# A change to a kernel

A Trainium2 kernel in raw Bass. Each change is traced through the code before it is run; then its result is given, and at the end why.

## The inputs

From the reference program:

~~~python
D_MODEL = 1024
BATCH = 1
SEQ = 256
DEPTH = 1
GRID_W = 64
CTX_LEN = 256
N_HEADS = 16
Q_RANK = 256
KV_RANK = 128
NOPE_DIM = 64
ROPE_DIM = 32
V_DIM = 64
ROPE_THETA = 10000.0
Q_BLOCK = 128
ATTN_SCALE = (NOPE_DIM + ROPE_DIM) ** -0.5
CONV_CH = D_MODEL
CONV_WIDTH = 31
CONV_HALF = CONV_WIDTH // 2
P_HEADS = 8
N_KEYS = 128
N_EXPERTS = N_KEYS * N_KEYS
P_DK = 256
P_TOPK = 16
P_CHUNK = 128
EPS = 1e-6
OFF_Q = 0
OFF_KV = Q_RANK
OFF_CONV = Q_RANK + KV_RANK + ROPE_DIM
OFF_GATE = OFF_CONV + 2 * CONV_CH
N_IN = OFF_GATE + 2 * D_MODEL
CHUNK = 64
QBLOCK = 128
SB_HEADS = 8
SB_HEAD_DIM = 64
SB_WIDTH = SB_HEADS * SB_HEAD_DIM
HG_HEADS = 8
HG_KDIM = 64
HG_VDIM = 64
HG_WIDTH = HG_HEADS * HG_KDIM
HG_VWIDTH = HG_HEADS * HG_VDIM
N_BRANCHES = 2
N_GROUPS = 4
EXPERTS_PER_GROUP = 4
N_EXPERTS_2 = N_GROUPS * EXPERTS_PER_GROUP
TOP_K_INNER = 2
D_EXPERT = 512
IN_COLS = 3 * SB_WIDTH + 2 * HG_WIDTH + 2 * HG_VWIDTH + N_BRANCHES * D_MODEL
_drawn_inputs = setup_inputs
def setup_inputs(seed=0):
    out = dict(first_inputs(seed))
    for name, value in second_inputs(seed + 1).items():
        if name != "x":
            out[name + "_2"] = value
    return out
def setup_inputs(seed=0):
    import zlib
    import numpy as np
    out = dict(_drawn_inputs(seed))
    spreads = {}
    factors = {'q_norm_g': 8.0,
     'kv_norm_g': 3.707,
     'conv_b': 2.738,
     'conv_ln_g': 2.699,
     'conv_ln_b': 5.574,
     'ln1_g_2': 3.234,
     'hg_norm_g_2': 15.208,
     'hg_lb_logits_2': 6.24,
     'b_router_expert_2': 59.312,
     'final_g_2': 7.487,
     'ln2_g_2': 8.0,
     'b_router_group_2': 8.0}
    for name, (base, spread) in spreads.items():
        noise = np.random.default_rng([zlib.crc32(name.encode()), seed]).standard_normal(out[name].shape)
        drawn = base * np.exp(spread * noise) if base else spread * noise
        out[name] = __import__('jax').numpy.asarray(drawn.astype(out[name].dtype))
    for name, factor in factors.items():
        out[name] = (out[name] * factor).astype(out[name].dtype)
    return out
~~~

## The kernel

This version passes the check below. Parts that the changes do not touch are left out, as marked.

~~~python
from contextlib import ExitStack
import numpy as np
import concourse.bass as bass
from concourse import mybir
F32 = mybir.dt.float32
I32 = mybir.dt.int32
U32 = mybir.dt.uint32
ALU = mybir.AluOpType
ACT = mybir.ActivationFunctionType
AX = mybir.AxisListType
P = 128
D = 1024
T = 256
TT = T // P
K = D // P
EPS = 1e-6
SLOT = 4096
RING = 3
GRID_W = 64
HEADS, NOPE, ROPE, VD = 16, 64, 32, 64
Q_RANK, KV_RANK = 256, 128
ATTN_SCALE = (NOPE + ROPE) ** -0.5
# ... lines 23 to 28 stand in the diff
NEXP = GROUPS * PER_GROUP
PAIRS = NEXP // 2
SEAT = 64
ROUNDS = T // SEAT
# ... lines 33 to 38 left out
                  ("hg_g", 4), ("lb0", 4), ("lb1", 4), ("ln2_g", K), ("final_g2", K)):
    VEC[_name] = (_at, _n)
    _at += _n
# ... lines 42 to 48 stand in the diff
STATS = ["x", "ctx", "q", "kv", "mean", "var", "x1", "x2", "xb", "hg0", "hg1", "x3", "x4"]
def attention_order():
    n_units = HEADS * TT
# ... lines 52 to 67 left out
def tile_plan():
    readers, first = [], {}
# ... lines 70 to 85 left out
    at = {}
# ... lines 87 to 108 left out
def build(nc, w, out):
    readers, TILE, ATT = tile_plan()
    order = attention_order()
    with ExitStack() as ctx:
        def sb(name, shape, dt=F32):
            return ctx.enter_context(nc.sbuf_tensor(name, shape, dt))
        def sem(name):
            return ctx.enter_context(nc.semaphore(name))
        ring = [sb(f"ring{i}", [P, SLOT]) for i in range(RING)]
        xT = sb("xT", [P, K, T])
        hT = sb("hT", [P, K, T])
# ... lines 120 to 123 left out
        pick = sb("pick", [P, 3, T])
# ... lines 125 to 131 left out
        psD = [ctx.enter_context(nc.psum_tensor(f"psD{i}", [P, 512], F32)) for i in range(4)]
        psY = ctx.enter_context(nc.psum_tensor("psY", [P, 2048], F32))
        ident, ones, iota = cst[:, 0:128], cst[:, 128:256], cst[:, 256:384]
# ... lines 135 to 138 left out
        def ar(at, *shape):
            n = int(np.prod(shape))
            v = arena[:, at:at + n]
            if len(shape) == 2:
                v = v.rearrange("p (a b) -> p a b", a=shape[0])
            if len(shape) == 3:
                v = v.rearrange("p (a b c) -> p a b c", a=shape[0], b=shape[1])
            return v
# ... lines 147 to 152 left out
        qT, kT, V = ar(14336, HEADS, T), ar(18432, HEADS, 2 * T), ar(26624, 4, D)
# ... lines 154 to 157 left out
        attnT = ar(4096, K, T)
        ypad, cacc, csig = ar(6144, 2, 288), ar(6720, 2, T), ar(7232, 3, T)
        krope = ar(3072, 2 * T)
# ... lines 161 to 184 stand in the diff
        cst2 = ar(896, 3, P)
        tri_lt, tri_gt, blk64 = cst2[:, 0, :], cst2[:, 1, :], cst2[:, 2, :]
        reset = ar(1280, 1024)
# ... lines 188 to 218 left out
        w_loaded = [sem(f"w_loaded{i}") for i in range(RING)]
        w_used = sem("w_used")
# ... lines 221 to 223 left out
        tile_free = {"act": sem("tile_free_act"), "dve": sem("tile_free_dve")}
# ... lines 225 to 243 left out
        x_ready = sem("x_ready")
        qp_ready, sc_ready = sem("qp_ready"), sem("sc_ready")
        dmax_ready, gexp_ready, idx_ready = sem("dmax_ready"), sem("gexp_ready"), sem("idx_ready")
# ... lines 247 to 252 stand in the diff
        lb_exp, lb_ready = sem("lb_exp"), sem("lb_ready")
        dl_ready, el_ready, xl_ready = sem("dl_ready"), sem("el_ready"), sem("xl_ready")
        zabs, sp_ready, nk_ready, arg_ready, a_exp, a_masked = (
# ... lines 256 to 268 left out
        PEER0, MOE0 = STREAM["peer"], STREAM["moe"]
        @block.sync
        def _(sp):
            def load(idx, src, n=SLOT):
                if idx >= RING:
                    sp.wait_ge(w_used, idx - RING + 1)
                sp.dma_start(ring[idx % RING][:, 0:n], src).then_inc(w_loaded[idx % RING], 16)
            for i in range(4):
                load(STREAM["mod1"] + i, w["w_mod"][i])
            for i in range(5):
                load(STREAM["w_in"] + i, w["w_in"][i])
            for i in range(4):
                load(STREAM["gate_mod2"] + 3 * i, w["w_in"][5 + i])
                for j in range(2):
                    load(STREAM["gate_mod2"] + 3 * i + 1 + j, w["w_mod"][4 + 2 * i + j])
            load(STREAM["w_uq"], w["w_uq"])
            load(STREAM["w_ukv"], w["w_ukv"], 2048)
            for i in range(4):
                load(STREAM["merge"] + i, w["w_o" if i % 2 == 0 else "w_pw"][i // 2])
            for i in range(2):
                load(STREAM["w_out"] + i, w["w_out"][i])
# ... lines 290 to 302 stand in the diff
            load(STREAM["branch2"] + 1, w["w_bhg"])
            for i in range(2):
                load(STREAM["w_out2"] + i, w["w_out2"][i])
            used = (2, 2, 4, 4, 5, 6)
            def expert_load(j, src):
                sp.dma_start(mslot[j][:, 0:SLOT], src).then_inc(m_loaded[j], 16)
            for j in range(3):
                sp.wait_ge(w_used, MOE0 + j - RING + 1)
                expert_load(j, w["experts"][j])
            sp.wait_ge(x_ready, 25)
            for j in range(3, 6):
                expert_load(j, w["experts"][j])
            sp.wait_ge(rounds_ready, 1)
            turns = sp.value_load(rounds[0:1, 1:2], min_val=PAIRS, max_val=PAIRS * ROUNDS)
            with sp.Fori(1, turns) as n:
                for j in range(6):
                    sp.wait_ge(m_used, n * 6 + (used[j] - 6))
                    expert_load(j, w["experts"][bass.ds(n % PAIRS * 6 + j, 1)].rearrange("a p n -> (a p) n"))
            sp.wait_ge(out_ready, K)
            sp.dma_start(out, hT[:].rearrange("p k t -> p (k t)")).then_inc(stored, 16)
            sp.wait_ge(stored, 16)
        @block.tensor
        def _(pe):
            def use(idx):
                pe.wait_ge(w_loaded[idx % RING], 16 * (idx // RING + 1))
                return ring[idx % RING]
            def tile(n):
                if n >= 4:
                    who = readers[n - 4]
                    pe.wait_ge(tile_free[who], readers[:n - 3].count(who))
                return psD[n % 4]
            def group(dst, pairs, frees=0):
                for i, (a, b) in enumerate(pairs):
                    last = nc.tensor.matmul(dst, a, b, start=(i == 0), stop=(i == len(pairs) - 1))
                    if i == 0 and frees:
                        last.then_inc(w_used, frees)
                return last
            def stat(name, lhs, parts, n=T, frees=0):
# ... lines 341 to 343 left out
                group(aux(i % 2)[:, 0:n], [(lhs, x) for x in parts], frees).then_inc(stat_ready, 1)
# ... lines 345 to 351 left out
            def modulation(b, idx, frees):
# ... lines 353 to 356 left out
                for k in range(K):
                    at = 32 * (k % 4)
                    last = nc.tensor.matmul(ps[at:at + 2, :], cS[:, k, :], wt[:, k * 512:(k + 1) * 512],
                                            start=k < 4, stop=k >= 4)
                    if k == 0 and frees:
                        last.then_inc(w_used, frees)
                last.then_inc(mparts_ready, 1)
            def modulation_sums(n, b):
                ps = tile(n)
                for i in range(2):
                    pe.wait_ge(mparts_copied, b + i + 1)
                    for f in range(4):
                        at = 8 * i + 2 * f
# ... lines 370 to 373 left out
            def pair(n, wt, f, src, frees=0):
                ps = tile(n)
                group(ps[:, 0:T], proj(wt, f, src), frees)
                group(ps[:, T:2 * T], proj(wt, f + 1, src)).then_inc(tile_ready, 1)
# ... lines 378 to 399 left out
            for i in range(4):
                at = STREAM["gate_mod2"] + 3 * i
# ... lines 402 to 411 left out
            for m in range(8):
                ps = tile(TILE["q"] + m)
                group(ps[:, 0:T], proj(wt, 2 * m, cqn, 2048, 2), 1 if m == 0 else 0)
                group(ps[:, T:2 * T], proj(wt, 2 * m + 1, cqn, 2048, 2)).then_inc(tile_ready, 1)
            wt = use(STREAM["w_ukv"])
            pe.wait_ge(qkv_norm_ready, 3)
            for h in range(HEADS):
                ps = tile(TILE["k"] + h)
                group(ps[0:NOPE, :], [(wt[:, h * NOPE:(h + 1) * NOPE], ckvn)]).then_inc(tile_ready, 1)
            for n in range(8):
                ps = tile(TILE["v"] + n)
                group(ps[:, :], [(ckvn[:, (n // 2) * P:(n // 2 + 1) * P],
                                  wt[:, D + (n % 2) * 512:D + (n % 2 + 1) * 512])]).then_inc(tile_ready, 1)
# ... lines 425 to 432 left out
            for kind, n in order:
                if kind == "S":
                    h, t = divmod(n, TT)
                    ps = tile(ATT[kind, n])
                    group(ps[:, :], [(qT[0:96, h, t * P:(t + 1) * P], kT[0:96, h, :])]).then_inc(tile_ready, 1)
# ... lines 438 to 453 left out
            for m in range(8):
                wa = use(STREAM["merge"] + 2 * (m // 4))
                ps = tile(TILE["merge"] + m)
                group(ps[:, 0:T], proj(wa, m % 4, attnT), 2 if m == 4 else 0)
                wc = use(STREAM["merge"] + 2 * (m // 4) + 1)
                group(ps[:, T:2 * T], proj(wc, m % 4, convz)).then_inc(tile_ready, 1)
# ... lines 460 to 466 left out
            for m in range(8):
                wt = use(STREAM["w_pq"] + m // 2)
                pair(TILE["pq"] + m, wt, 2 * (m % 2), hT, 1 - m % 2)
            wt = use(STREAM["keys"])
            pe.wait_ge(qp_ready, 8)
            for n in range(8):
                t, g = divmod(n, 4)
                ps = tile(TILE["scores"] + n)
                for j in range(4):
                    hp = 4 * g + j
                    last = group(ps[:, j * P:(j + 1) * P],
# ... lines 478 to 483 stand in the diff
                for j in range(3):
# ... lines 485 to 496 stand in the diff
                    last.then_inc(gb_done, 1)
            def expert_u(wt, half, bank, frees):
                group(psD[bank][:, 0:T], [(wt[:, half * D + k * P:half * D + (k + 1) * P], hT[:, k, :])
                                          for k in range(K)], frees).then_inc(u_done, 1)
            def expert_v(wt, half, buf):
                for m in range(K):
                    last = nc.tensor.matmul(psY[:, m * T:(m + 1) * T],
# ... lines 504 to 514 stand in the diff
                        pe.wait_ge(w_loaded[nxt % RING], it * 16 + 16 * (nxt // RING + 1))
                    pe.wait_ge(gelu_done, it * 6 + (c + 2))
# ... lines 517 to 526 stand in the diff
            stat("x2", ones, chunks(sq2), frees=1)
            pe.wait_ge(sq_ready, 8)
            stat("xb", ones, chunks(sq2))
            pe.wait_ge(h_ready, 3)
            for m in range(4):
                wt = use(STREAM["w_in2"] + m // 2)
                pair(TILE["qks"] + m, wt, 2 * (m % 2), hT, 1 if m == 2 else 0)
            def by_token(n, wt, t, frees):
                ps = tile(n)
                group(ps[:, :], [(hT[:, k, t * P:(t + 1) * P], wt[:, k * 512:(k + 1) * 512]) for k in range(K)],
# ... lines 537 to 542 left out
            for kind, n in second_order():
# ... lines 544 to 550 left out
                elif kind == "z":
# ... lines 552 to 554 left out
                    group(ps[:, T:3 * P], [(ks[lo:lo + SBD, hp, P:T], qs[lo:lo + SBD, hp, P:T])]).then_inc(tile_ready, 1)
# ... lines 556 to 563 left out
            at = TILE["hglev"]
# ... lines 565 to 602 left out
            pe.wait_ge(tile_free["dve"], readers[:TILE["hglev"] + 34].count("dve"))
# ... lines 604 to 611 left out
            for m in range(8):
                ps = tile(TILE["merge2"] + m)
                group(ps[:, 0:T], proj(wa, m, ysb, D, 4), 1 if m == 0 else 0)
                group(ps[:, T:2 * T], proj(wc, m, ohg, D, 4)).then_inc(tile_ready, 1)
# ... lines 616 to 664 left out
            turns = pe.value_load(rounds[0:1, 1:2], min_val=PAIRS, max_val=PAIRS * ROUNDS)
# ... lines 666 to 710 left out
        def _(act):
# ... lines 712 to 716 left out
            def fn(dst, src, f, **kw):
                return nc.scalar.activation(dst, src, f, **kw)
            def flat(a):
                return a.rearrange("p a t -> p (a t)")
# ... lines 721 to 744 left out
            def modulation_parts(b):
                act.wait_ge(mparts_ready, b + 1)
                fn(mparts[:, b % 2, :], aux(2 + b % 2), ACT.Copy).then_inc(mparts_copied, 1)
            def modulation_out(n, b):
                ps = take(n)
                fn(flat(mod[:, 4 * b:4 * b + 8, :]), ps[:, 0:16], ACT.Copy).then_inc(tile_free["act"], 1)
# ... lines 751 to 755 left out
            fn(flat(cq), ps[:, :], ACT.Copy).then_inc(tile_free["act"], 1)
            for i in range(2):
# ... lines 758 to 760 left out
                fn(krope[64:hi, i * T:(i + 1) * T], ps[64:hi, T:2 * T], ACT.Copy).then_inc(tile_free["act"], 1)
# ... lines 762 to 773 left out
            for i in range(4):
                for m, n in ((2 * i, f"gate{i}"), (2 * i + 1, f"gate{i}b")):
                    ps = take(TILE[n])
                    fn(flat(gates[:, 2 * m:2 * m + 2, :]), ps[:, :], ACT.Sigmoid).then_inc(tile_free["act"], 1)
# ... lines 778 to 782 left out
            for h in range(HEADS):
                ps = take(TILE["k"] + h)
                fn(kT[0:NOPE, h, :], ps[0:NOPE, :], ACT.Copy).then_inc(tile_free["act"], 1)
            act.wait_ge(tile_free["act"], readers[:TILE["k"] + HEADS].count("act"))
            act.sem_inc(k_ready, HEADS)
            for n in range(8):
                ps = take(TILE["v"] + n)
                fn(V[:, n // 2, (n % 2) * 512:(n % 2 + 1) * 512], ps[:, :], ACT.Copy).then_inc(tile_free["act"], 1)
            act.wait_ge(tile_free["act"], readers[:TILE["v"] + 8].count("act"))
            act.sem_inc(v_ready, 8)
# ... lines 793 to 800 left out
            def turned(n):
# ... lines 802 to 805 left out
                fn(PT[:, h % 2, :, t * P:(t + 1) * P], aux(2 + n % 2).rearrange("p (j q) -> p j q", j=4),
                   ACT.Copy).then_inc(pt_copied, 1)
            n_units = HEADS * TT
            for n in range(n_units + 1):
                if n < n_units:
# ... lines 811 to 817 left out
                    act.sem_inc(tile_free["act"], 1)
# ... lines 819 to 821 left out
            square(flat(sq), xT[:].rearrange("p a b -> p (a b)"))
            root()
            for m in range(8):
                ps = take(TILE["pq"] + m)
                fn(flat(qpT[:, 2 * m:2 * m + 2, :]), ps[:, :], ACT.Copy).then_inc(tile_free["act"], 1)
            act.wait_ge(tile_free["act"], readers[:TILE["pq"] + 8].count("act"))
            act.sem_inc(qp_ready, 8)
            for n in range(8):
                t, g = divmod(n, 4)
                ps = take(TILE["scores"] + n)
                fn(sc[:, t, 4 * g:4 * g + 4, :].rearrange("p a b -> p (a b)"), ps[:, :],
# ... lines 833 to 838 stand in the diff
                fn(g, g, ACT.Exp).then_inc(gexp_ready, 1)
# ... lines 840 to 853 stand in the diff
                    fn(gel[:, j, :], psD[j][:, 0:T], ACT.Gelu).then_inc(gelu_done, 1)
            act.wait_ge(x_ready, 16)
            act.dma_start(arena[:, 0:896], w["lmask"].bitcast(F32)).then_inc(in_cst2, 16)
            act.dma_start(arena[:, 896:1280], w["cst2"]).then_inc(in_cst2, 16)
            act.dma_start(reset, w["reset"]).then_inc(in_cst2, 16)
            square(flat(sq2), xT[:].rearrange("p a b -> p (a b)"))
# ... lines 860 to 866 left out
            for m in range(4):
                ps = take(TILE["qks"] + m)
                dst = (qs if m < 2 else ks)[:, 2 * (m % 2):2 * (m % 2) + 2, :]
                fn(flat(dst), ps[:, :], ACT.Copy, scale=SBD ** -0.5 if m < 2 else 1.0).then_inc(tile_free["act"], 1)
            act.wait_ge(tile_free["act"], readers[:TILE["qks"] + 4].count("act"))
            act.sem_inc(blk2["qks"], 4)
            for t in range(TT):
                ps = take(TILE["vs"] + t)
                fn(vs[:, t, :], ps[:, :], ACT.Copy).then_inc(tile_free["act"], 1)
            places = [(d, i) for d in (qh, fh, ih, gh) for i in range(2)]
            for kind, n in second_order():
                i = TILE[f"{kind}{n}"]
                if kind == "p":
# ... lines 880 to 887 left out
                    fn(dst, ps[:, :], ACT.Copy).then_inc(tile_free["act"], 1)
                elif kind == "z":
# ... lines 890 to 895 left out
                    fn(z[:, 1, :], z[:, 1, :], ACT.Ln, bias=1.0).then_inc(sp_ready, 1)
# ... lines 897 to 899 left out
            act.wait_ge(tile_free["act"], readers[:TILE["hglev"]].count("act"))
            fn(flat(fh), flat(fh), ACT.Sigmoid).then_inc(blk2["sig"], 1)
            fn(flat(gates2), flat(gates2), ACT.Sigmoid).then_inc(blk2["gates"], 1)
            fn(flat(qh), flat(qh), ACT.Silu).then_inc(blk2["qh"], 1)
            fn(flat(gh), flat(gh), ACT.Silu).then_inc(blk2["gh"], 1)
            act.sem_inc(blk2["ih"], 2)
            act.wait_ge(f_ready, 1)
            fn(flat(lf), flat(fh), ACT.Ln).then_inc(lf_ready, 1)
            for level in range(1, 9):
                act.wait_ge(dl_ready, level)
                fn(flat(El), flat(Dl), ACT.Exp).then_inc(el_ready, 1)
            for hp in range(4):
                ps = take(TILE["osb"] + hp)
                fn(ysb[:, hp, :], ps[:, 0:T], ACT.Copy).then_inc(tile_free["act"], 1)
            for hp in range(4):
                ps = take(TILE["ohg"] + hp)
                fn(ohg[:, hp, :], ps[:, 0:T], ACT.Copy).then_inc(tile_free["act"], 1)
            act.wait_ge(tile_free["act"], readers[:TILE["ohg"] + 4].count("act"))
            act.sem_inc(osb_ready, 4)
# ... lines 919 to 923 left out
            act.dma_start(b_router, w["b_router"].broadcast_to([P, 20])).then_inc(in_router, 16)
# ... lines 925 to 927 left out
            for n in range(4):
                ps = take(TILE["hrow"] + n)
                fn(hrow[:, n // 2, (n % 2) * 512:(n % 2 + 1) * 512], ps[:, :], ACT.Copy).then_inc(tile_free["act"], 1)
# ... lines 931 to 935 left out
            turns = act.value_load(rounds[0:1, 1:2], min_val=PAIRS, max_val=PAIRS * ROUNDS)
            def seated_out(half, count):
                act.wait_ge(seated_done, count)
                fn(flat(seated[:, 4 * half:4 * half + 4, :]), psD[0][:, :], ACT.Copy).then_inc(seated_ready, 1)
            seated_out(0, 1)
            seated_out(1, 2)
            with act.Fori(0, turns) as n:
                for side, bank in ((0, 1), (1, 3)):
                    act.wait_ge(gu_done, n * 2 + (side + 1))
                    fn(sgl[64:128, side, :], psD[bank][0:64, :], ACT.Silu).then_inc(silu_done, 1)
                seated_out(0, n * 2 + 3)
                act.wait_ge(hidT_done, n + 1)
                fn(flat(hidT), psD[2][:, :], ACT.Copy).then_inc(hidT_ready, 1)
                seated_out(1, n * 2 + 4)
                for side, bank in ((0, 1), (1, 3)):
                    act.wait_ge(down_done, n * 2 + (side + 1))
                    fn(yrow[64 * side:64 * (side + 1), 0:512], psD[bank][0:64, :], ACT.Copy).then_inc(yrow_act, 1)
# ... lines 953 to 956 left out
        def _(pool):
            pool.wait_ge(rstd_ready, 2)
            r = wk(512, T).rearrange("p (a t) -> p a t", a=1).broadcast_to([P, K, T])
# ... lines 960 to 964 left out
                                               mod[:, k, 1:2], ALU.mult, ALU.add)
            last.then_inc(ctx_norm_ready, 1)
            pool.wait_ge(krope_ready, 1)
# ... lines 968 to 973 stand in the diff
            def seq(ins):
                step[0] += 1
                ins.then_inc(dve_step, 1)
# ... lines 977 to 981 left out
            def take(n):
                dve.wait_ge(tile_ready, n + 1)
                return psD[n % 4]
            tt, ts, stt = nc.vector.tensor_tensor, nc.vector.tensor_scalar, nc.vector.scalar_tensor_tensor
            def flat(a):
                return a.rearrange("p a t -> p (a t)")
# ... lines 988 to 990 left out
            def inverse(name, dim, n=T):
# ... lines 992 to 995 left out
                ts(wk(0, n), aux(i % 2)[:, 0:n], 1.0 / dim, EPS, ALU.mult, ALU.add).then_inc(stat_used, 1)
# ... lines 997 to 1002 left out
            nc.vector.memset(psY[:, 1024:2048], 0.0).then_inc(mparts_zero, 1)
# ... lines 1004 to 1022 left out
            for m in range(K):
# ... lines 1024 to 1028 left out
                dve.sem_inc(glu_used, 1)
# ... lines 1030 to 1049 left out
            dve.wait_ge(tile_free["act"], readers[:TILE["mod2_3"] + 1].count("act"))
# ... lines 1051 to 1063 left out
            ts(wk(0, T), aux(STATS.index("mean") % 2)[:, 0:T], 1.0 / D, None, ALU.mult).then_inc(stat_used, 1)
            dve.wait_ge(stat_used, STATS.index("mean") + 1)
            tt(convz, convz, over(wk(0, T), K), ALU.subtract).then_inc(convc_ready, 1)
# ... lines 1067 to 1076 left out
            for n in range(n_units + 1):
                if n < n_units:
                    ps = take(ATT["S", n])
                    seq(nc.vector.tensor_reduce(row_max[:, n:n + 1], ps[:, :], AX.X, ALU.max))
                    ts(row_bias[:, n:n + 1], row_max[:, n:n + 1], -ATTN_SCALE, None, ALU.mult).then_inc(nbias, 1)
                if n:
# ... lines 1083 to 1085 left out
                    ts(Pb[:, i % 2, :], Pb[:, i % 2, :], row_inv[:, i:i + 1], None, ALU.mult).then_inc(p_ready, 1)
# ... lines 1087 to 1091 left out
            def merge(first, g, pairs, dst):
                for m in range(8):
                    ps = take(first + m).rearrange("p (a t) -> p a t", a=2)
                    tt(pairs[:, m % 2], ps, g[:, m], ALU.mult).then_inc(tile_free["dve"], 1)
                    dve.wait_ge(tile_free["dve"], readers[:first + m + 1].count("dve"))
                    tt(dst[:, m, :], pairs[:, m % 2, 0, :], pairs[:, m % 2, 1, :], ALU.add).then_inc(merged_ready, 1)
            merge(TILE["merge"], gp, mpair, merged)
            for m in range(4):
# ... lines 1100 to 1105 left out
                dve.sem_inc(tile_free["dve"], 1)
# ... lines 1107 to 1116 left out
            normed(6, hT, lambda k: gx[:, 2, k:k + 1], lambda k: mod[:, 24 + k, 0:1]).then_inc(h_ready, 1)
# ... lines 1118 to 1125 left out
            for t in range(TT):
# ... lines 1127 to 1142 left out
                tt(gt, bt, bt[:, :, 0:1].broadcast_to([P, PH, TOPK]), ALU.subtract).then_inc(dmax_ready, 1)
# ... lines 1144 to 1151 left out
                for j, eq in enumerate((eqa, eqb)):
# ... lines 1153 to 1159 left out
                    mark(nc.vector.tensor_reduce(chosen[:, j, t * P:(t + 1) * P], eq, AX.X, ALU.add))
                dve.wait_ge(gexp_ready, t + 1)
                gs = gate_sum[:, t * PH:(t + 1) * PH]
# ... lines 1163 to 1165 left out
                tt(gt, gt, gs.rearrange("p (h a) -> p h a", a=1).broadcast_to([P, PH, TOPK]),
                   ALU.mult).then_inc(chosen_ready, 1)
            for t in range(TT):
                ps = take(TILE["trans"] + t)
                nc.vector.tensor_copy(pick[:, :, t * P:(t + 1) * P],
# ... lines 1171 to 1197 stand in the diff
            m0, d0, d1 = lbv[:, 0, :], lbv[:, 1, :], lbv[:, 2, :]
            seq(tt(m0, vcol("lb0", 0, 4), vcol("lb1", 0, 4), ALU.max))
            mark(tt(d0, vcol("lb0", 0, 4), m0, ALU.subtract))
            seq(tt(d1, vcol("lb1", 0, 4), m0, ALU.subtract))
            dve.sem_inc(lb_ready, 1)
            dve.wait_ge(x_ready, 16)
            inverse("x2", D)
            normed(7, xT, lambda k: vcol("final_g", k)).then_inc(x_ready, 1)
            dve.wait_ge(x_ready, 17)
            inverse("xb", D)
            normed(8, hT, lambda k: vcol("ln1_g", k)).then_inc(h_ready, 1)
# ... lines 1209 to 1218 left out
            for kind, n in second_order():
                i = TILE.get(f"{kind}{n}")
                z = sbz[:, n % 2]
                if kind == "z":
# ... lines 1223 to 1226 left out
                    dve.wait_ge(tile_free["dve"], readers[:i + 1].count("dve"))
                    tt(diagonal(z[:, 3, :]), diagonal(z[:, 3, :]), tri2, ALU.mult).then_inc(nk_ready, 1)
                elif kind == "l":
                    ps = take(i)
                    dve.wait_ge(dve_step, step[0])
                    tt(z[:, 4, :], z[:, 2, :], ps[:, 0:3 * P], ALU.subtract).then_inc(arg_ready, 1)
                    dve.wait_ge(arg_ready, n + 1)
                    dve.sem_inc(tile_free["dve"], 1)
# ... lines 1235 to 1243 left out
            ts(flat(kh), flat(fh), -1.0, 1.0, ALU.mult, ALU.add).then_inc(f_ready, 1)
            dve.wait_ge(lf_ready, 1)
            seq(nc.vector.tensor_tensor_scan(flat(cum), reset, flat(lf), 0.0, ALU.mult, ALU.add))
            at = TILE["hglev"]
            dve.wait_ge(f_ready, 1)
            dve.wait_ge(blk2["qh"], 1)
            def weights(level):
                if level >= 2:
                    dve.wait_ge(el_ready, level - 1)
                if level <= 6:
# ... lines 1254 to 1258 left out
                    tt(d[:, :, 1, :], v[:, :, 1, :], mid, ALU.subtract).then_inc(dl_ready, 1)
# ... lines 1260 to 1331 left out
            iota4 = iota[:, 0:4].rearrange("p (a n) -> p a n", a=1).broadcast_to([P, TT, 4])
# ... lines 1333 to 1390 left out
            dve.wait_ge(tile_free["dve"], readers.count("dve"))
# ... lines 1392 to 1406 left out
            tt(hots, iota64, seat0, ALU.is_equal).then_inc(hot_ready, 1)
            nc.vector.memset(psY[:, :], 0.0).then_inc(y_zero, 1)
            dve.wait_ge(rounds_ready, 1)
            turns = dve.value_load(rounds[0:1, 1:2], min_val=PAIRS, max_val=PAIRS * ROUNDS)
            with dve.Fori(0, turns) as n:
# ... lines 1412 to 1415 left out
                tt(hots, iota64, by_seat(seat, n + 1), ALU.is_equal).then_inc(hot_ready, 1)
# ... lines 1417 to 1421 left out
                nc.vector.tensor_copy(yrow[0:64, 512:D], psD[1][64:128, :]).then_inc(yrow_dve, 1)
                dve.wait_ge(hotT_done, n + 1)
                nc.vector.tensor_copy(hotT, psD[0][:, 0:T]).then_inc(hotT_ready, 1)
                dve.wait_ge(down_done, n * 2 + 2)
                nc.vector.tensor_copy(yrow[64:128, 512:D], psD[3][64:128, :]).then_inc(yrow_dve, 1)
            dve.wait_ge(scattered, turns)
            for k in range(K):
                tt(xT[:, k, :], psY[:, k * T:(k + 1) * T], xT[:, k, :], ALU.add).then_inc(x_ready, 1)
# ... lines 1430 to 1432 left out
            for k in range(K):
                stt(hT[:, k, :], xT[:, k, :], vcol("final_g2", k), r, ALU.mult, ALU.mult).then_inc(out_ready, 1)
# ... lines 1435 to 1461 left out
def pack(i):
    def a(name):
        return np.asarray(i[name], np.float32)
# ... lines 1465 to 1470 left out
    g0 = c0 + 2 * D
    order = list(range(kv0 + KV_RANK)) + list(range(kv0 + 64, r0)) + list(range(r0, c0)) + list(r0 + swap)
    for m in range(K):
        order += list(range(c0 + m * P, c0 + (m + 1) * P)) + list(range(c0 + D + m * P, c0 + D + (m + 1) * P))
    order += list(range(g0, g0 + 2 * D))
    uq = []
    for h in range(HEADS):
# ... lines 1478 to 1488 stand in the diff
        experts[p, 2 * side] = cols(a("w_exp_gate_2")[0, e])[0]
        experts[p, 2 * side + 1] = cols(a("w_exp_up_2")[0, e])[0]
        experts[p, 4 + side] = cols(a("w_exp_down_2")[0, e], D)[0]
    lb = a("hg_lb_logits_2")
    vec = np.concatenate([feat(v) for v in (
# ... lines 1494 to 1497 left out
    router = np.concatenate([a("w_router_group_2")[0], a("w_router_expert_2")[0]], 1)
    return {
# ... lines 1500 to 1502 left out
        "w_ukv": ukv,
        "w_o": cols(a("w_o_mla")[0]),
        "w_pw": cols(a("w_pw")[0]),
# ... lines 1506 to 1512 stand in the diff
        "w_out2": cols(a("w_out_2")[0]),
        "experts": experts.reshape(3 * NEXP, P, SLOT),
        "cT": np.stack([feat(c), feat(a("c_ctx"))], 2).reshape(P, 2 * K),
        "xT": x.T.reshape(K, P, T).transpose(1, 0, 2).reshape(P, K * T),
        "ctxT": ctx_in.T.reshape(K, P, T).transpose(1, 0, 2).reshape(P, K * T),
        "cst": cst, "vec": vec,
        "conv_w": a("conv_w")[0].T.reshape(K, P, TAPS).transpose(1, 0, 2).reshape(P, K * TAPS),
        "lmask": lmask, "cst2": cst2, "reset": reset,
        "w_router": router.reshape(K, P, 20).transpose(1, 0, 2).reshape(P, 160),
        "b_router": np.concatenate([a("b_router_group_2")[0], a("b_router_expert_2")[0]])[None],
# ... lines 1523 to 1535 left out
~~~

## The check

Each version is built for the chip and then run in the instruction-level simulator with its race detector on. The run must end, and the outputs must be finite and agree with the reference within bounds. A version can fail by a data race, a semaphore race, a deadlock, NaN or inf, wrong values, a read of memory that it has not written, or a refusal by the build. The simulator fills memory that was never written with NaN and refuses most reads of bytes that still belong to an earlier tile. The race detector takes semaphore waits and drains, with what follows from them, as order. Queue order serves between TensorE's matmuls and transposes, except in the row-tile case below; on another engine it does not order a compute instruction's write after an earlier compute instruction's read, whatever the distance. It also counts as data races, when nothing orders them, two engines on one PSUM bank and 32-partition quadrant, reads included; two matmuls from different row tiles of one tiling mode into one bank and quadrant; and two Pool instructions in which different Q7 cores both read or both write the same 16 partitions, the cores being counted from each operand's start partition. A wait on an engine's compute instruction covers its earlier compute instructions. Most reads of SBUF or PSUM bytes last written under another tensor's name are refused, padding included.

## Change 1, to the kernel above

~~~diff
--- before.py
+++ after.py
@@ -23,6 +23,8 @@
 TAPS = 31
 HALF = TAPS // 2
 PH, TOPK, NKEYS = 8, 16, 128
+EARLY = 36
+MAIN = NKEYS - EARLY
 SBH, SBD = 8, 64
 CHUNK = 64
 GROUPS, PER_GROUP = 4, 4
@@ -42,7 +44,8 @@
 NVEC = _at
 STREAM, BLOCKS = {}, 0
 for _name, _n in (("mod1", 4), ("w_in", 5), ("gate_mod2", 12), ("w_uq", 1), ("w_ukv", 1),
-                  ("merge", 4), ("w_out", 2), ("w_pq", 4), ("keys", 1), ("peer", 64),
+                  ("merge", 4), ("w_out", 2), ("w_pq", 4), ("keys", 1), ("early_u", EARLY // 4),
+                  ("early_v", EARLY // 4), ("peer", MAIN // 2),
                   ("w_in2", 11), ("branch2", 2), ("w_out2", 2), ("moe", 48)):
     STREAM[_name] = BLOCKS
     BLOCKS += _n
@@ -161,24 +164,26 @@
         rt1, rt2 = ar(0, 2, 2 * T), ar(1024, 2, 2 * T)
         merged = ar(14336, K, T)
         mpair = ar(16384, 2, 2, T)
-        qpT = ar(0, 16, T)
-        sc = ar(4096, TT, 16, NKEYS)
-        sc2 = ar(8192, 16, NKEYS)
-        sv, sf = ar(10240, TT * 16, TOPK), ar(10752, TT * 16, TOPK)
-        si = ar(11264, TT * 16, TOPK).bitcast(U32)
-        cand = ar(11776, TT * PH, 256)
-        cand2 = ar(15872, PH, 256)
-        best, ci = ar(17920, TT * PH, TOPK), ar(18176, TT * PH, TOPK).bitcast(U32)
-        cif, cjf = ar(18432, TT * PH, TOPK), ar(18688, TT * PH, TOPK)
-        cij = ar(18944, 2, TT * PH * TOPK).bitcast(U32)
-        chosen = ar(19456, 3, TT * PH * TOPK)
-        eqa, eqb = ar(20480, PH * TOPK, TOPK), ar(22528, PH * TOPK, TOPK)
+        R0 = EARLY * T
+        sc = ar(R0, TT, 16, NKEYS)
+        sc2 = ar(R0 + 4096, 16, NKEYS)
+        sv, sf = ar(R0 + 6144, TT * 16, TOPK), ar(R0 + 6656, TT * 16, TOPK)
+        si = ar(R0 + 7168, TT * 16, TOPK).bitcast(U32)
+        cand = ar(R0 + 7680, TT * PH, 256)
+        cand2 = ar(R0 + 11776, PH, 256)
+        best, ci = ar(R0 + 13824, TT * PH, TOPK), ar(R0 + 14080, TT * PH, TOPK).bitcast(U32)
+        cif, cjf = ar(R0 + 14336, TT * PH, TOPK), ar(R0 + 14592, TT * PH, TOPK)
+        cij = ar(R0 + 14848, 2, TT * PH * TOPK).bitcast(U32)
+        chosen = ar(R0 + 15360, 3, TT * PH * TOPK)
+        eqa, eqb = ar(R0 + 16384, PH * TOPK, TOPK), ar(R0 + 18432, PH * TOPK, TOPK)
+        qpT = ar(R0 + 16384, 16, T)
         gate_all = ar(0, NKEYS, T)
         conv_w = pick[:].rearrange("p a t -> p (a t)")[:, 0:K * TAPS]
         xn = ar(14336, K, T)
         csq = ar(12288, K, T)
         one_a, one_b = work[:, 0:1024].rearrange("p (b t e) -> p b t e", b=2, t=4), \
             work[:, 1024:2048].rearrange("p (b t e) -> p b t e", b=2, t=4)
+        iota4 = iota.rearrange("p (a e) -> p a e", a=1).broadcast_to([P, 4, P])
         gel = work[:, 0:512].rearrange("p (b t) -> p b t", b=2)
         wgt = work[:, 512:1024].rearrange("p (b t) -> p b t", b=2)
         lmask = ar(0, LEVELS, P).bitcast(U32)
@@ -247,6 +252,8 @@
         chosen_ready, pick_ready = sem("chosen_ready"), sem("pick_ready")
         a_ready, b_ready, gb_done, gate_copied = sem("a_ready"), sem("b_ready"), sem("gb_done"), sem("gate_copied")
         y_zero = sem("y_zero")
+        early_done, early_ready, early_gated = sem("early_done"), sem("early_ready"), sem("early_gated")
+        b_diff, b_square = sem("b_diff"), sem("b_square")
         u_done, gelu_done, wgt_done, v_done = sem("u_done"), sem("gelu_done"), sem("wgt_done"), sem("v_done")
         blk2 = {n: sem("r2_" + n) for n in ("qks", "vs", "qh", "sig", "ih", "gh", "gates")}
         f_ready, lf_ready, hgsum_ready = sem("f_ready"), sem("lf_ready"), sem("hgsum_ready")
@@ -290,13 +297,16 @@
             for i in range(4):
                 load(STREAM["w_pq"] + i, w["w_pq"][i])
             load(STREAM["keys"], w["keys"], 2048)
-            with sp.Fori(0, 21) as it:
-                for j in range(RING):
-                    sp.wait_ge(w_used, it * RING + (PEER0 + j - RING + 1))
-                    slot = (PEER0 + j) % RING
-                    sp.dma_start(ring[slot][:], w["tables"][bass.ds(it * RING + j, 1)]
-                                 .rearrange("a p n -> (a p) n")).then_inc(w_loaded[slot], 16)
-            load(PEER0 + 63, w["tables"][63])
+            for name, src in (("early_u", "early_u"), ("early_v", "early_v"), ("peer", "tables")):
+                at, n = STREAM[name], w[src].shape[0]
+                with sp.Fori(0, n // RING) as it:
+                    for j in range(RING):
+                        sp.wait_ge(w_used, it * RING + (at + j - RING + 1))
+                        slot = (at + j) % RING
+                        sp.dma_start(ring[slot][:], w[src][bass.ds(it * RING + j, 1)]
+                                     .rearrange("a p n -> (a p) n")).then_inc(w_loaded[slot], 16)
+                for i in range(n - n % RING, n):
+                    load(at + i, w[src][i])
             for i in range(11):
                 load(STREAM["w_in2"] + i, w["w_in2"][i])
             load(STREAM["branch2"], w["w_bsb"])
@@ -478,6 +488,22 @@
                                  [(qpT[:, hp, t * P:(t + 1) * P], wt[:, hp * P:(hp + 1) * P])],
                                  1 if n + j == 0 else 0)
                 last.then_inc(tile_ready, 1)
+            E0 = STREAM["early_u"]
+            pe.wait_ge(tile_free["act"], readers[:TILE["scores"] + 8].count("act"))
+            pe.sem_inc(early_ready, 2)
+            with pe.Fori(0, EARLY // 12) as it:
+                for j in range(6):
+                    slot = (E0 + j // 2) % RING
+                    if j % 2 == 0:
+                        pe.wait_ge(w_loaded[slot], it * 16 + 16 * ((E0 + j // 2) // RING + 1))
+                    pe.wait_ge(early_ready, it * 6 + (j + 1))
+                    for i in range(2):
+                        at = (2 * (j % 2) + i) * D
+                        last = group(psD[j % 2][:, i * T:(i + 1) * T],
+                                     [(ring[slot][:, at + k * P:at + (k + 1) * P], hT[:, k, :]) for k in range(K)],
+                                     1 if (j % 2) + i == 0 else 0)
+                    last.then_inc(early_done, 1)
+            pe.wait_ge(early_ready, EARLY // 2 + 2)
             for t in range(TT):
                 pe.wait_ge(chosen_ready, t + 1)
                 ps = tile(TILE["trans"] + t)
@@ -485,12 +511,14 @@
                     last = nc.tensor.transpose(ps[:, j * P:(j + 1) * P], chosen[:, j, t * P:(t + 1) * P], ident)
                 last.then_inc(tile_ready, 1)
             pe.wait_ge(pick_ready, 2)
+            pe.sem_inc(early_gated, 2)
             pe.sem_inc(gb_done, 2)
             with pe.Fori(0, T // 8) as it:
                 for j in range(2):
                     pe.wait_ge(a_ready, it * 2 + (j + 1))
                     pe.wait_ge(b_ready, it * 2 + (j + 1))
                     pe.wait_ge(gate_copied, it * 2 + (j + 1))
+                    pe.wait_ge(early_gated, it * 2 + (j + 1))
                     for i in range(4):
                         last = nc.tensor.matmul(psD[2 + j][:, i * P:(i + 1) * P], one_a[:, j, i, :],
                                                 one_b[:, j, i, :], start=True, stop=True)
@@ -504,11 +532,26 @@
                                             wt[:, (2 + half) * D + m * P:(2 + half) * D + (m + 1) * P],
                                             wgt[:, buf, :], start=False, stop=False, skip_group_check=True)
                 last.then_inc(v_done, 1)
+            pe.wait_ge(y_zero, 1)
+            pe.wait_ge(early_gated, T // 4 + 2)
+            V0 = STREAM["early_v"]
+            with pe.Fori(0, EARLY // 12) as it:
+                for j in range(12):
+                    slot = (V0 + j // 4) % RING
+                    if j % 4 == 0:
+                        pe.wait_ge(w_loaded[slot], it * 16 + 16 * ((V0 + j // 4) // RING + 1))
+                    for m in range(K):
+                        last = nc.tensor.matmul(psY[:, m * T:(m + 1) * T],
+                                                ring[slot][:, (j % 4) * D + m * P:(j % 4) * D + (m + 1) * P],
+                                                gate_all[:, bass.ds(it * 12 + j, 1), :].rearrange("p a t -> p (a t)"),
+                                                start=False, stop=False, skip_group_check=True)
+                        if j % 4 + m == 0:
+                            last.then_inc(w_used, 1)
             pe.sem_inc(v_done, 2)
-            pe.wait_ge(y_zero, 1)
             wt = use(PEER0)
             expert_u(wt, 0, 0, 0)
-            with pe.Fori(0, 21) as it:
+            turns = (MAIN // 2 - 1) // RING
+            with pe.Fori(0, turns) as it:
                 for c in range(2 * RING):
                     if c % 2:
                         nxt = PEER0 + (c + 1) // 2
@@ -517,10 +560,10 @@
                     expert_u(ring[(PEER0 + (c + 1) // 2) % RING], (c + 1) % 2, (c + 1) % 2, 1 - c % 2)
                     pe.wait_ge(wgt_done, it * 6 + (c + 3))
                     expert_v(ring[(PEER0 + c // 2) % RING], c % 2, c % 2)
-            last_slot = ring[(PEER0 + 63) % RING]
-            pe.wait_ge(gelu_done, 128)
+            last_slot = ring[(PEER0 + MAIN // 2 - 1) % RING]
+            pe.wait_ge(gelu_done, MAIN)
             expert_u(last_slot, 1, 1, 1)
-            for c in range(126, 128):
+            for c in range(MAIN - 2, MAIN):
                 pe.wait_ge(wgt_done, c + 3)
                 expert_v(last_slot, c % 2, c % 2)
             pe.wait_ge(sq_ready, 7)
@@ -833,6 +876,11 @@
                    ACT.Copy).then_inc(tile_free["act"], 1)
             act.wait_ge(tile_free["act"], readers[:TILE["scores"] + 8].count("act"))
             act.sem_inc(sc_ready, 1)
+            with act.Fori(0, EARLY // 12) as it:
+                for j in range(6):
+                    act.wait_ge(early_done, it * 6 + (j + 1))
+                    fn(flat(gate_all[:, bass.ds(it * 12 + 2 * j, 2), :]), psD[j % 2][:, :],
+                       ACT.Gelu).then_inc(early_ready, 1)
             for t in range(TT):
                 act.wait_ge(dmax_ready, t + 1)
                 g = chosen[:, 2, t * P:(t + 1) * P]
@@ -840,14 +888,25 @@
             by_tok = gate_all.rearrange("p e t -> p t e")
             act.wait_ge(pick_ready, 2)
             act.sem_inc(gate_copied, 2)
-            with act.Fori(0, T // 8) as it:
+            def one_hot(at, j):
+                act.wait_ge(b_square, at)
+                fn(one_b[:, j], one_b[:, j], ACT.Relu, scale=-1.0, bias=1.0).then_inc(b_ready, 1)
+            one_hot(1, 0)
+            one_hot(2, 1)
+            def gates_out(tok, j):
+                fn(by_tok[:, tok, EARLY:], psD[2 + j].rearrange("p (t e) -> p t e", t=4)[:, :, EARLY:],
+                   ACT.Copy).then_inc(gate_copied, 1)
+            with act.Fori(0, T // 8 - 1) as it:
                 for j in range(2):
                     act.wait_ge(gb_done, it * 2 + (j + 3))
-                    fn(by_tok[:, bass.ds(it * 8 + 4 * j, 4), :], psD[2 + j].rearrange("p (t e) -> p t e", t=4),
-                       ACT.Copy).then_inc(gate_copied, 1)
+                    gates_out(bass.ds(it * 8 + 4 * j, 4), j)
+                    one_hot(it * 2 + (j + 3), j)
+            for j in range(2):
+                act.wait_ge(gb_done, T // 4 + j + 1)
+                gates_out(slice(T - 8 + 4 * j, T - 4 + 4 * j), j)
             act.wait_ge(gate_copied, T // 4 + 2)
             act.sem_inc(gelu_done, 2)
-            with act.Fori(0, NKEYS // 2) as it:
+            with act.Fori(0, MAIN // 2) as it:
                 for j in range(2):
                     act.wait_ge(u_done, it * 2 + (j + 1))
                     act.wait_ge(wgt_done, it * 2 + (j + 1))
@@ -968,6 +1027,15 @@
             for j in range(2):
                 src = krope[64:96, j * T:(j + 1) * T].rearrange("p (a t) -> p a t", a=1).broadcast_to([32, HEADS, T])
                 nc.gpsimd.tensor_copy(kT[64:96, :, j * T:(j + 1) * T], src).then_inc(kr_spread, 1)
+            pool.wait_ge(pick_ready, 2)
+            with pool.Fori(0, T // 8) as it:
+                for j in range(2):
+                    pool.wait_ge(gb_done, it * 2 + (j + 1))
+                    e2 = pick[:, 1, bass.ds(it * 8 + 4 * j, 4)].rearrange("p (t a) -> p t a", a=1)
+                    nc.gpsimd.tensor_tensor(one_b[:, j], iota4, e2.broadcast_to([P, 4, P]),
+                                            ALU.subtract).then_inc(b_diff, 1)
+                    pool.wait_ge(b_diff, it * 2 + (j + 1))
+                    nc.gpsimd.tensor_tensor(one_b[:, j], one_b[:, j], one_b[:, j], ALU.mult).then_inc(b_square, 1)
         @block.vector
         def _(dve):
             step = [0]
@@ -1171,27 +1239,40 @@
                                       ps[:, 0:3 * P].rearrange("p (a t) -> p a t", a=3)).then_inc(pick_ready, 1)
             dve.wait_ge(pick_ready, 2)
             dve.sem_inc(tile_free["dve"], 2)
-            iota4 = iota.rearrange("p (a e) -> p a e", a=1).broadcast_to([P, 4, P])
-            with dve.Fori(0, T // 8) as it:
+            by_tok = gate_all.rearrange("p e t -> p t e")
+            def gate_early(tok, j):
+                a = by_tok[:, tok, 0:EARLY]
+                tt(a, psD[2 + j].rearrange("p (t e) -> p t e", t=4)[:, :, 0:EARLY], a,
+                   ALU.mult).then_inc(early_gated, 1)
+            def gate_rows(it, j):
+                for i in range(4):
+                    tok = bass.ds(it * 8 + (4 * j + i), 1)
+                    last = ts(one_a[:, j, i, :], iota, pick[:, 0, tok], pick[:, 2, tok], ALU.is_equal, ALU.mult)
+                last.then_inc(a_ready, 1)
+            dve.wait_ge(early_ready, EARLY // 2 + 2)
+            for j in range(2):
+                dve.wait_ge(gb_done, j + 1)
+                gate_rows(0, j)
+            with dve.Fori(1, T // 8) as it:
                 for j in range(2):
                     dve.wait_ge(gb_done, it * 2 + (j + 1))
-                    for i in range(4):
-                        tok = bass.ds(it * 8 + (4 * j + i), 1)
-                        last = ts(one_a[:, j, i, :], iota, pick[:, 0, tok], pick[:, 2, tok], ALU.is_equal, ALU.mult)
-                    last.then_inc(a_ready, 1)
-                    e2 = pick[:, 1, bass.ds(it * 8 + 4 * j, 4)].rearrange("p (t a) -> p t a", a=1)
-                    tt(one_b[:, j], iota4, e2.broadcast_to([P, 4, P]), ALU.is_equal).then_inc(b_ready, 1)
+                    dve.wait_ge(gate_copied, it * 2 + (j + 1))
+                    gate_early(bass.ds(it * 8 + (4 * j - 8), 4), j)
+                    gate_rows(it, j)
+            for j in range(2):
+                dve.wait_ge(gate_copied, T // 4 + j + 1)
+                gate_early(slice(T - 8 + 4 * j, T - 4 + 4 * j), j)
             dve.wait_ge(stat_used, STATS.index("x1") + 1)
             nc.vector.memset(psY[:, :], 0.0).then_inc(y_zero, 1)
             dve.wait_ge(gate_copied, T // 4 + 2)
             dve.sem_inc(wgt_done, 2)
-            with dve.Fori(0, NKEYS // 2) as it:
+            with dve.Fori(0, MAIN // 2) as it:
                 for j in range(2):
                     dve.wait_ge(gelu_done, it * 2 + (j + 3))
                     dve.wait_ge(v_done, it * 2 + (j + 1))
-                    tt(wgt[:, j, :], gel[:, j, :], gate_all[:, bass.ds(it * 2 + j, 1), :].rearrange("p a t -> p (a t)"),
+                    tt(wgt[:, j, :], gel[:, j, :], gate_all[:, bass.ds(it * 2 + (EARLY + j), 1), :].rearrange("p a t -> p (a t)"),
                        ALU.mult).then_inc(wgt_done, 1)
-            dve.wait_ge(v_done, NKEYS + 2)
+            dve.wait_ge(v_done, MAIN + 2)
             for k in range(K):
                 stt(xT[:, k, :], psY[:, k * T:(k + 1) * T], mod[:, 40 + k, 0:1], xT[:, k, :],
                     ALU.mult, ALU.add).then_inc(x_ready, 1)
@@ -1478,11 +1559,13 @@
         b = h * (NOPE + ROPE)
         uq += list(range(b, b + NOPE + ROPE)) + list(b + NOPE + swap)
     ukv = a("w_ukv")[0].reshape(P, HEADS, 2, 64).transpose(0, 2, 1, 3).reshape(P, 2 * D)
-    u = a("u_experts")[0].reshape(P, NKEYS, K, P).transpose(1, 3, 2, 0).reshape(NKEYS // 2, 2, P, D)
-    v = a("v_experts")[0].reshape(P, NKEYS, D).transpose(1, 0, 2).reshape(NKEYS // 2, 2, P, D)
-    tables = np.empty((NKEYS // 2, P, 4, D), np.float32)
-    tables[:, :, 0:2] = u.transpose(0, 2, 1, 3)
-    tables[:, :, 2:4] = v.transpose(0, 2, 1, 3)
+    u = a("u_experts")[0].reshape(P, NKEYS, K, P).transpose(1, 3, 2, 0).reshape(NKEYS, P, D)
+    v = a("v_experts")[0].reshape(P, NKEYS, D).transpose(1, 0, 2)
+    tables = np.empty((MAIN // 2, P, 4, D), np.float32)
+    tables[:, :, 0:2] = u[EARLY:].reshape(MAIN // 2, 2, P, D).transpose(0, 2, 1, 3)
+    tables[:, :, 2:4] = v[EARLY:].reshape(MAIN // 2, 2, P, D).transpose(0, 2, 1, 3)
+    early_u, early_v = (x[:EARLY].reshape(EARLY // 4, 4, P, D).transpose(0, 2, 1, 3).reshape(EARLY // 4, P, SLOT)
+                        for x in (u, v))
     experts = np.empty((PAIRS, 6, P, SLOT), np.float32)
     for e in range(NEXP):
         p, side = divmod(e, 2)
@@ -1506,7 +1589,7 @@
         "w_out": cols(a("w_out")[0]),
         "w_pq": cols(a("w_pq")[0]),
         "keys": a("sub_keys")[0].reshape(16, NKEYS, P).transpose(2, 0, 1).reshape(P, 2048),
-        "tables": tables.reshape(NKEYS // 2, P, SLOT),
+        "early_u": early_u, "early_v": early_v, "tables": tables.reshape(MAIN // 2, P, SLOT),
         "w_in2": cols(a("w_in_2")[0]),
         "w_bsb": cols(a("w_branch_sb_2")[0], D)[0],
         "w_bhg": cols(a("w_branch_hg_2")[0], D)[0],
~~~

### Trace

1. The diff, in order.
- `EARLY = 36`, `MAIN = 92`. `STREAM` gains `early_u` (9) and `early_v` (9), and `peer` becomes 46.
- Arena views move to `R0 = 9216`, `qpT` aliases `eqa`/`eqb`, and `iota4` moves to the outer scope.
- Five new semaphores are added: `early_done`, `early_ready`, `early_gated`, `b_diff`, `b_square`.
- SP has three load loops in place of one.
- PE gets an early U loop into `psD[0]`/`psD[1]`, an `early_gated` wait on gate tiles, an early V loop into `psY`, and new peer trip counts.
- ACT gets an early Gelu into `gate_all` rows 0..35, a Relu on `one_b`, and gate copies of rows 36 and up.
- Pool builds the squared difference in `one_b`.
- DVE gets `gate_early`, `gate_rows`, and a peer loop over 92 rows.
- `pack` splits the tables.

2. Stream positions. The sizes 4+5+12+1+1+4+2+4 put `keys` at 33, `early_u` at 34, `early_v` at 43, `peer` at 52 and `w_in2` at 98. The old peer began at 34 with 64 blocks, so `w_in2` was also at 98. Later indices hold.

3. Loads. `early_u` and `early_v` have n=9: three trips of three, and `range(9, 9)` is empty. `tables` has n=46: 15 trips, then `load(PEER0 + 45)`. Block 34 goes to slot 1 as that slot's 12th load. PE waits for `16 * (34 // 3 + 1)` = 192, which is 12 loads. Block 36, slot 0, waits for 16*13, matching loads 0,3,..,36. Block 43 is slot 1's 15th load, and 43//3+1 = 15. Block 52 is the 18th, and 52//3+1 = 18.

4. Is a slot overwritten while it is still read? The first matmul of a block increments `w_used`, so that increment means the previous block is finished. In early U the condition `(j % 2) + i == 0` fires once per block, at j = 0, 2, 4: nine times, the first freeing `keys`. In early V, `j % 4 + m == 0` fires at j = 0, 4, 8: nine times, the first freeing the last U block. In peer, `1 - c % 2` fires at c = 0, 2, 4, the first after all early V work. That gives 45, plus one from `expert_u(last_slot, 1, 1, 1)`, which is 46. The total of 64 matches the 64 before. Load 54 needs `w_used` 52, reached at peer c=0, and its first use is at c=3. No stall and no early overwrite.

5. Arena in fp32 words. `sc` 9216–13312, `sc2` –15360, `sv` –15872, `sf` –16384, `si` –16896, `cand` –20992, `cand2` –23040, `best` –23296, `ci` –23552, `cif` –23808, `cjf` –24064, `cij` –24576, `chosen` –25344, `eqa` 25600–27648, `eqb` –29696, `qpT` 25600–29696. All lie inside `gate_all`'s 32768. Rows 0..35 of `gate_all` are words 0–9216, so early Gelu touches none of the routing data.

6. Could DVE write `eqa` while PE reads `qpT`? `sc_ready` is raised after `tile_free["act"]` covers all score tiles, and those copies followed the matmuls. The kept routing code takes its scores from there; its wait on `sc_ready` is in omitted lines. Older DVE and PE users of words 0–9216 precede `h_ready`, which precedes the pq tiles and so ACT's writes. The omitted lines might place other views here.

7. Early U banks. PE first waits for every score tile to be freed, then `pe.sem_inc(early_ready, 2)`. Unit u = 6*it+j waits for u+1. Unit 0 needs 1, unit 2 needs 3 (unit 0's Gelu), unit 17 needs 18. There are 3*6 = 18 units of two rows, hence 36. ACT's destination is row 12*it+2*j. PE's columns select row `2 * (j % 2) + i` of block j//2, which is row 2j+i. The transposes wait for 20 = 18+2, so a transpose tile in either bank is safe. ACT's increments depend on `early_done`, which comes after the PE seed, so there is no ambiguous increment.

8. Gate group u = 2*it+j. The seeded `gb_done` gives u+3 when group u completes.
- DVE at u=2 waits `gb_done` 3 and `gate_copied` 3, handles tokens `8 - 8` = 0..3 (group 0), then builds rows for group 2.
- PE for group 2 waits `early_gated` 3 (seed 2 plus group 0), `gate_copied` 3, `a_ready` 3 and `b_ready` 3.
- ACT at it=0, j=0 waits `gb_done` 3, copies group 0, then waits `b_square` 3.
- Pool for group 2 waits for `gb_done` 3, and then for its own `b_diff` 3.
No cycle. At the end, ACT waits 65 and 66 for groups 62 and 63. DVE waits the same of `gate_copied` and uses tokens 248..255. DVE increments are 31*2+2 = 64, and PE waits for 66.

9. Do ACT and DVE meet in bank 2 or 3? DVE reads group u only after ACT's `gate_copied` for it. ACT next reads that bank after `gb_done` for u+2, which needed `early_gated` for u. PE's write waits for both readers. The Trainium skill's PSUM page calls even two reads of one bank and quadrant a collision; these waits exclude it. ACT's rows 36.. and DVE's rows 0..35 are disjoint bytes.

10. `one_b` ownership. Pool writes buffer j for group u after `gb_done` u+1, so group u-2's matmuls are finished, and they had waited for ACT's Relu. `b_diff` orders the in-place square, `b_square` hands it to ACT, and `b_ready` hands it to PE. All operands of the new Pool loop start at partition 0, so in that loop each core has its own 16 partitions. Values: difference 0 gives Relu(1)=1; an integer difference of at least 1 gives Relu(≤0)=0. Pool touches only SBUF. Bias 1.0 is already used by the Ln.

11. Does the later `iota4 = iota[:, 0:4]` in the DVE function break a name? It makes the name local there, but DVE no longer reads `iota4` before it. Pool reads the outer one.

12. Operands of `gate_early`: one PSUM input, one SBUF input, SBUF output, each [P, 4, 36]. `early_ready` 20 orders it after the Gelu writes. Gelu times gate equals the old `wgt`.

13. Early V waits for `y_zero`, after the memset, and `early_gated` 66. All matmuls are without start, so zeros make accumulate and overwrite equal. Rows 12*it+j use quarter j%4 of block j//4, matching `reshape(EARLY // 4, 4, P, D)`. `gel`/`wgt` overlay `one_a`, whose readers ended before `gate_copied` 66.

14. Peer end. 15 trips of 6 give units up to 90 by `expert_u`, and unit 91 follows the wait `gelu_done` 92. V units 90 and 91 wait `wgt_done` 93 and 94 (seed 2). DVE waits `v_done` 94. The table index `EARLY + j` matches `u[EARLY:]`.

15. Weighing. Every counter closes at both ends and no overlap is unguarded in the printed lines. The riskiest new access is DVE's read of `psD[2 + j]` beside ACT's; `dve.wait_ge(gate_copied, it * 2 + (j + 1))` with PE's `early_gated` wait closes it. What remains is omitted views in the arena and the total semaphore count. The forecast is a pass.

Verdict before the run: it passes the check (chance of passing: 84 in 100).

### Result

The version passed the check.

## Why change 1 passed

A near version failed with a data race:

~~~text
RaceCondition: Single-core race (core 0)
WRITE(ring1) without proper synchronization with prior op READ(ring1) which is PE instruction #1974, but this WRITE is only synchronized with PE instructions through #1970. The current op is SDMA packets on HWDGE queue of SP (qSPDynamicHW) engines 0,1,2,3,4,5,6,7,8,9,10,11,12,13,14,15 (#55 on engine 0).
Prior Instruction I-2197 :  PE Matmult out=[dt.float32@psD1_set:[[512, 128], [1, 256]]] in=[dt.float32@hT_set+1024:[[2048, 128], [1, 256]], dt.float32@ring1_set+1536:[[4096, 128], [1, 128]]] start_tensor_calc=False stop_tensor_calc=False tile_size=(128, 128) tile_position=(0, 0) 
[cut]
~~~

From that version to this one:

~~~diff
--- before.py
+++ after.py
@@ -510,6 +510,4 @@
                 for j in range(3):
                     last = nc.tensor.transpose(ps[:, j * P:(j + 1) * P], chosen[:, j, t * P:(t + 1) * P], ident)
-                    if t + j == 0:
-                        last.then_inc(w_used, 1)
                 last.then_inc(tile_ready, 1)
             pe.wait_ge(pick_ready, 2)
@@ -548,5 +546,5 @@
                                                 gate_all[:, bass.ds(it * 12 + j, 1), :].rearrange("p a t -> p (a t)"),
                                                 start=False, stop=False, skip_group_check=True)
-                        if m == 7 and j % 4 == 3:
+                        if j % 4 + m == 0:
                             last.then_inc(w_used, 1)
             pe.sem_inc(v_done, 2)
~~~

The place most easily broken is ring-slot reuse where early V hands over to the peer loop. `sp.wait_ge(w_used, it * RING + (at + j - RING + 1))` lets load 55 overwrite ring1, which holds block 52, at `w_used` 53. The rule, from the code, is that the count may reach n only when blocks up to n-1 have had their last read.

In this version early U gives 9, early V 9 through `if j % 4 + m == 0`, and peer 46. At peer c=0 the count reaches 52, covering blocks 0 to 51. It reaches 53 only at c=2, after `expert_v` has read block 52 for the last time.

The near version added an increment in the first transpose and freed each early V block at its own last matmul. The count was then already 52 before the peer loop, and c=0 made it 53 while block 52 was still in use. Its total was 65 for 64 blocks.

The message fits. PE #1974 writes psD1 and reads ring1 at 1536, which is k=4 of half 1 in `expert_u`. The DMA is ordered only through #1970, the k=0 matmul that carries the increment. `expert_u(last_slot, 1, 1, 1)` has the same shape and slot, but the load that overwrites its block is load 100. The message's DMA is #55 on SP's queue, which fits load 55 if the loads are counted from 0 as they run, and so the first peer trip.

On a chip. No chip run of this version is shown, and a pass in the simulator leaves that open.

The trace in hindsight. Step 4 decided it. Its accounting (9, 9, 45 plus 1, and `w_used` 52 at peer c=0) recounts correctly and is what the near version broke.

One statement in it is false: "The first matmul of a block increments `w_used`". In the peer blocks the increment is on the first matmul of the second half, after eight matmuls of that block. The conclusion that the previous block is finished still holds.

Step 15 names the `psD[2 + j]` read as riskiest, while the near version failed at the ring. Step 6 rests on left-out lines for the `sc_ready` wait and the older arena users. The pass settles that, and the doubts about omitted views and semaphore count, for the simulator and build.

To carry over. When a streamed load is split into phases that free a shared ring, recount the release semaphore at each phase boundary, and check that the increment reaching each load's threshold follows the last read of the block being overwritten.
